# A change to a kernel

A Trainium2 kernel in Tile. Each change is traced through the code before it is run; then its result is given, and at the end why.

## The inputs

From the reference program:

~~~python
D_MODEL = 1024
BATCH = 1
SEQ = 2048
DEPTH = 1
D_MIX = D_MODEL
RWKV_WIDTH = D_MIX // 2
RWKV_HEAD_DIM = 64
RWKV_HEADS = RWKV_WIDTH // RWKV_HEAD_DIM
DECAY_LORA = 64
ICLR_LORA = 64
GATE_LORA = 128
GLA_V_WIDTH = D_MIX - RWKV_WIDTH
GLA_HEADS = 4
GLA_DV = GLA_V_WIDTH // GLA_HEADS
GLA_DK = GLA_DV // 2
GLA_K_WIDTH = GLA_HEADS * GLA_DK
GLA_GATE_LORA = 16
GLA_TAU = 16.0
GLA_CHUNK = 16
N_GROUPS = 4
EXPERTS_PER_GROUP = 8
N_EXPERTS = N_GROUPS * EXPERTS_PER_GROUP
TOP_K = 2
D_EXPERT = 512
MOE_BLOCK = 128
RMS_EPS = 1e-6
RWKV_GN_EPS = 64e-5
RWKV_SPLITS = (RWKV_WIDTH, RWKV_WIDTH, RWKV_WIDTH, DECAY_LORA, DECAY_LORA, ICLR_LORA, ICLR_LORA, GATE_LORA)
GLA_SPLITS = (GLA_K_WIDTH, GLA_K_WIDTH, GLA_V_WIDTH, GLA_GATE_LORA, GLA_GATE_LORA, GLA_V_WIDTH)
RWKV_COLS = sum(RWKV_SPLITS)
D_IN_PROJ = RWKV_COLS + sum(GLA_SPLITS)
kernel_name = 'bidir_hybrid_rwkv7_gla_hmoe'
~~~

The reference program's inputs, by name, type and shape:

~~~text
x: float32 [1, 2048, 1024]
ln1_w: float32 [1, 1024]
w_in: float32 [1, 1024, 3488]
rw_mu: float32 [1, 1920]
rw_w0_f: float32 [1, 512]
rw_w2_f: float32 [1, 64, 512]
rw_w0_b: float32 [1, 512]
rw_w2_b: float32 [1, 64, 512]
rw_a0_f: float32 [1, 512]
rw_a2_f: float32 [1, 64, 512]
rw_a0_b: float32 [1, 512]
rw_a2_b: float32 [1, 64, 512]
rw_g2: float32 [1, 128, 512]
rw_k_k: float32 [1, 512]
rw_k_a: float32 [1, 512]
rw_r_k: float32 [1, 8, 64]
rw_ln_w: float32 [1, 512]
rw_ln_b: float32 [1, 512]
gla_gw2_f: float32 [1, 16, 256]
gla_gb_f: float32 [1, 256]
gla_gw2_b: float32 [1, 16, 256]
gla_gb_b: float32 [1, 256]
gla_norm_w: float32 [1, 512]
w_out: float32 [1, 1024, 1024]
ln2_w: float32 [1, 1024]
moe_w_coarse: float32 [1, 1024, 4]
moe_b_coarse: float32 [1, 4]
moe_w_fine: float32 [1, 1024, 32]
moe_b_fine: float32 [1, 32]
moe_w_gate: float32 [1, 32, 1024, 512]
moe_w_up: float32 [1, 32, 1024, 512]
moe_w_down: float32 [1, 32, 512, 1024]
ln_f_w: float32 [1024]
~~~

## The kernel

This version passes the check below. Parts that the changes do not touch are left out, as marked.

~~~python
import math
from contextlib import ExitStack
import concourse.bass as bass
import concourse.tile as tile
from concourse import mybir
from concourse._compat import with_exitstack
from concourse.masks import make_identity
F32 = mybir.dt.float32
F16 = mybir.dt.float16
F32R = mybir.dt.float32r
I32 = mybir.dt.int32
AF = mybir.ActivationFunctionType
ALU = mybir.AluOpType
AX = mybir.AxisListType
PSUM = bass.MemoryType.PSUM
DRAM = bass.MemoryType.DRAM
T = 2048
D = 1024
NT = T // 128
CH = 64
NCH = T // CH
NP = 4
# ... lines 23 to 29 left out
NV = sum(n for _, n in VECS)
# ... lines 31 to 36 left out
def tile_kernel(ctx, tc, I, out, dbg=None, stop=99):
    nc = tc.nc
    V, S, G, P = nc.vector, nc.scalar, nc.gpsimd, nc.tensor
    dram = ctx.enter_context(tc.tile_pool(name="dram", bufs=1, space=DRAM))
    const = ctx.enter_context(tc.tile_pool(name="const", bufs=1))
# ... lines 42 to 44 left out
    sBG = dram.tile([NT, 128, 2, NP, 128], F32, name="sBG")
    sVT = dram.tile([NT, 128, 512], F32, name="sVT")
    sY = dram.tile([NT, 128, NP, 128], F32, name="sY")
# ... lines 48 to 50 left out
    sGQ = dram.tile([NT, 128, 4, 256], F32, name="sGQ")
    sGV = dram.tile([NT, 128, 512], F32, name="sGV")
    sGL = dram.tile([64, T], F32, name="sGL")
    sGM = dram.tile([128, 4, NT, 2], F32, name="sGM")
    sOG = dram.tile([NT, 128, 4, 128], F32, name="sOG")
    sGO = dram.tile([NT, 128, 512], F32, name="sGO")
    sX2 = dram.tile([NT, 128, D], F32, name="sX2")
# ... lines 58 to 66 left out
    fdec = const.tile([128, 2, NP, NCH + 1], F32, name="fdec")
# ... lines 68 to 90 left out
    for d, s in enumerate("fb"):
# ... lines 92 to 100 left out
        V.tensor_scalar(v, ss, scale, eps, op0=ALU.mult, op1=ALU.add)
        S.activation(y, v, AF.Sqrt)
        V.reciprocal(y, y)
        V.scalar_tensor_tensor(u, y, v, y, op0=ALU.mult, op1=ALU.mult)
        V.tensor_scalar(u, u, -0.5, 1.5, op0=ALU.mult, op1=ALU.add)
        V.tensor_tensor(y, y, u, op=ALU.mult)
# ... lines 107 to 112 left out
    xh = big.tile([128, 8, T], F16, name="xh")
    xl = big.tile([128, 8, T], F16, name="xl")
    def split(wh, wl, src):
        S.activation(wh, src, AF.Copy, scale=SW)
        V.scalar_tensor_tensor(wl, src, SW, wh, op0=ALU.mult, op1=ALU.subtract)
    def weights(c0, wh, wl, n=128):
        for q in range(2):
            wr = wp.tile([128, 4, 128], F32, name="wr", bufs=3)
            nc.sync.dma_start(wr[:, :, :n], I["w_in"][0, q * 512:(q + 1) * 512, c0:c0 + n].rearrange("(k p) c -> p k c", p=128))
            split(wh[:, 4 * q:4 * q + 4, 0:n], wl[:, 4 * q:4 * q + 4, 0:n], wr[:, :, :n])
    def halves(c0, bufs):
        wh = wp.tile([128, 8, 128], F16, name="wh", bufs=bufs)
        wl = wp.tile([128, 8, 128], F16, name="wl", bufs=bufs)
        weights(c0, wh, wl)
        return wh, wl
# ... lines 128 to 138 stand in the diff
            if next(gen, 0) == 0:
                return True
    pr = ExitStack()
    lo = pr.enter_context(pool("lo"))
    pch = pr.enter_context(pool("pch", 3))
    sb = pr.enter_context(pool("sb", 2))
    pm = pr.enter_context(pool("pm", 2, space=PSUM))
    def stream(cts, fin):
        wts = [halves(ct * 128, 4) for ct in cts]
        old = None
        for j in range(5):
            pf, qt = [], []
            for i in range(3):
# ... lines 152 to 158 stand in the diff
                        G.memset(p[:, 0:1], 0.0)
                    else:
                        G.tensor_copy(p[:, 0:1], old[0][i][:, 512:513])
                    pf.append(p)
                    qt.append(q)
                if j > 0:
                    po, qo = old[0][i], old[1][i]
                    if j < 4:
                        G.tensor_copy(po[:, 513:514], pf[i][:, 1:2])
                    else:
                        G.memset(po[:, 513:514], 0.0)
                    s = sb.tile([128, 512], F32, name="s")
                    G.tensor_tensor(s, po[:, 0:512], po[:, 2:514], op=ALU.add)
                    V.scalar_tensor_tensor(qo, s, hm[:, cts[i]:cts[i] + 1], qo, op0=ALU.mult, op1=ALU.add)
                if j < 4:
                    yield
            if j > 0:
                fin(j - 1, old[1])
                yield
# ... lines 178 to 181 left out
    for d, sg in ((0, 1), (1, -1)):
        for hf in range(2):
            rr = slice(64 * hf, 64 * hf + 64)
            for q, base in ((0, -1), (1, 0)):
                G.affine_select(out=mG[d][rr, 64 * q:64 * q + 64], in_=rmask[rr, 0:64], pattern=[[sg, 64]],
# ... lines 187 to 191 left out
    for i, nme in enumerate(("rw_w2_f", "rw_w2_b", "rw_a2_f", "rw_a2_b")):
# ... lines 193 to 199 left out
    def low(j, tiles):
        for i, z in enumerate(tiles[0:2]):
# ... lines 202 to 210 left out
        z = tiles[2]
        S.activation(z, z, AF.Tanh, scale=0.5)
        V.tensor_scalar(z, z, 0.5, 0.5, op0=ALU.mult, op1=ALU.add)
        for pi in range(NP):
            ps = pm.tile([128, 512], F32, name="ms")
            P.matmul(ps, g2[:, pi * 128:(pi + 1) * 128], z, start=True, stop=True)
            gs = sb.tile([128, 512], F32, name="gs")
            S.activation(gs, ps, AF.Copy)
            nc.sync.dma_start(sBG[j * 4:(j + 1) * 4, :, 0, pi, :].rearrange("c p t -> p c t"),
                              gs.rearrange("p (c t) -> p c t", t=128))
    with pool("p0", 2) as p0:
        L0 = stream((12, 13, 14), low)
        l1b = p0.tile([128, D], F32, name="l1b", bufs=1)
        nc.scalar.dma_start(l1b, bass.AP(tensor=I["ln1_w"].tensor, offset=I["ln1_w"].offset, ap=[[0, 128], [1, D]]))
        for t in range(NT):
            xt = p0.tile([128, D], F32, name="xt")
            (nc.sync if t % 2 else nc.scalar).dma_start(xt, I["x"][0, t * 128:(t + 1) * 128, :])
            sq = p0.tile([128, D], F32, name="sq", bufs=1)
            ss = p0.tile([128, 1], F32, name="ss")
            S.activation(sq, xt, AF.Square, accum_out=ss)
            rs = rsqrt(p0, ss, 1.0 / D, 1e-6)
            V.scalar_tensor_tensor(xt, xt, rs, l1b, op0=ALU.mult, op1=ALU.mult)
            o = slice(t * 128, (t + 1) * 128)
            for hf in range(2):
                pt = pm.tile([128, 512], F32, name=f"gr{hf}")
                for k in range(4):
# ... lines 237 to 244 stand in the diff
    def scan_ops(d, pi, bi, r, k, kk, lt):
        o = slice((bi % 2) * 256, (bi % 2) * 256 + 256)
        cs = slice(pi * 128, (pi + 1) * 128)
        c4 = slice(4 * bi, 4 * bi + 4)
        pz = pm.tile([128, 512], F32, name="ms")
        for i in range(2):
            P.matmul(pz[:, 256 * i:256 * i + 256], lwh[:, 2 * i + d, cs], lt[:, 2 * i + d, :], start=True, stop=False)
            P.matmul(pz[:, 256 * i:256 * i + 256], lwl[:, 2 * i + d, cs], lt[0:64, 2 * i + d, :], start=False, stop=True)
        L = sb.tile([128, 256], F32, name="L")
# ... lines 254 to 256 left out
        V.tensor_scalar(L, L, 0.5, 0.5, op0=ALU.mult, op1=ALU.add)
        V.tensor_tensor_scan(L, rmask, L, 0.0, op0=ALU.mult, op1=ALU.add)
# ... lines 259 to 261 left out
        for E, sc in ((EP, -KAP), (EM, KAP)):
            G.memset(E[:, :, 0:1], 1.0)
            S.activation(E[:, :, 1:CH + 1], sp(L), AF.Exp, scale=sc)
        V.tensor_copy(fdec[:, d, pi, bi * 4 + 1:bi * 4 + 5], EP[:, :, CH])
        kd = sb.tile([128, 256], F32, name="kd", bufs=4)
        V.tensor_scalar(kd, ta, hka[:, pi:pi + 1], oka[:, pi:pi + 1], op0=ALU.mult, op1=ALU.add)
        G.tensor_tensor(kd, kd, k[:, o], op=ALU.mult)
        O = sb.tile([128, 4, 4, CH], F32, name="O")
        lo_, hi_ = slice(0, CH), slice(1, CH + 1)
# ... lines 271 to 277 left out
        G.tensor_tensor(O[:, :, ik, :], sp(kd), eb, op=ALU.mult)
# ... lines 279 to 281 left out
    def gram(d, pi, bi, O, go):
        c4 = slice(4 * bi, 4 * bi + 4)
        gt = sa.tile([128, 4, 2, 128], F32, name="gt")
        for hh in range(2):
            rr = slice(64 * hh, 64 * hh + 64)
            pg_ = pm.tile([128, 4, 128], F32, name=f"gr{hh}")
            for c in range(4):
                P.matmul(pg_[:, c, :], O[rr, c, 0:2, :], O[rr, c, 2:4, :], start=True, stop=True)
            V.tensor_tensor(gt[:, :, hh, :], pg_, mG[d][:, None, :].to_broadcast([128, 4, 128]), op=ALU.mult)
        h2 = slice(2 * pi, 2 * pi + 2)
# ... lines 292 to 301 left out
        G.tensor_tensor(bks, O[:, :, 0:2, :].rearrange("p c a t -> p c (a t)"),
                        fdec[:, d, pi, f0:f0 + 4].unsqueeze(2).to_broadcast([128, 4, 128]), op=ALU.mult)
        return bks
    def tokmajor(d, pi, bi, bks):
        c4 = slice(4 * bi, 4 * bi + 4)
# ... lines 307 to 309 left out
        bt = sa.tile([128, 4, 128], F32, name="bt")
        S.activation(bt, pt, AF.Copy)
        nc.sync.dma_start(sBT[d][c4, :, pi, :].rearrange("c p x -> p c x"), bt)
    def inverse(d, pi, go):
        wb = sa.tile([128, 32, 32], F32, name="wb", bufs=1)
        nc.sync.dma_start(wb, sW[pi, d].rearrange("k b (i j) -> (k b) i j", j=32))
        yield
        qb = sa.tile([128, 32, 32], F32, name="qb", bufs=1)
        G.memset(qb, 0.0)
        G.memset(qb.rearrange("p a b -> p (a b)")[:, 0:1024:33], 1.0)
        tb = sa.tile([128, 16 * 16], F32, name="tb", bufs=1)
        if d == 0:
            steps = [(u, slice(0, u), slice(u, 32)) for u in range(31, 0, -1)]
        else:
            steps = [(u, slice(u + 1, 32), slice(0, u + 1)) for u in range(31)]
        for u, ra, ca in steps:
            m, n = ra.stop - ra.start, ca.stop - ca.start
            t_ = tb[:, 0:m * n].rearrange("p (a b) -> p a b", b=n)
            V.tensor_tensor(t_, wb[:, ra, u:u + 1].to_broadcast([128, m, n]), qb[:, u:u + 1, ca].to_broadcast([128, m, n]), op=ALU.mult)
            V.tensor_tensor(qb[:, ra, ca], qb[:, ra, ca], t_, op=ALU.add)
            if u % 7 == 6:
                yield
# ... lines 332 to 336 left out
        for bk in range(2):
            for hh in range(2):
                nc.sync.dma_start(dst[:, 32 * bk:32 * bk + 32, hh, 32 * bk:32 * bk + 32],
                                  qb[64 * bk + hh:64 * bk + 64:2])
        qq = []
        for i in range(2):
# ... lines 343 to 345 left out
            qq.append(z)
        src = (go, qq[0])
        yield
        yield
        for i in range(2):
            yield
            ps = pm.tile([128, 16, 32], F32, name="ms")
            for b in range(16):
                for q in range(4):
                    rr = slice(32 * q, 32 * q + 32)
                    P.matmul(ps[rr, b, :], src[0][rr, b, :], src[1][rr, b, :], start=True, stop=True)
            z = sa.tile([128, 16, 32], F32, name="zo", bufs=1)
            S.activation(z, ps, AF.Copy)
            src = (z, qq[1])
        for q in range(4):
            for hh in range(2):
                nc.sync.dma_start(
                    dst[8 * q:8 * q + 8, 32 * d:32 * d + 32, hh, 32 - 32 * d:64 - 32 * d].rearrange("c i j -> i c j"),
                    src[0][32 * q:32 * q + 32].rearrange("i (c h) j -> i c h j", h=2)[:, :, hh, :])
    G.memset(fdec[:, :, :, 0:1], 1.0)
    ready = {}
    def operands(pi):
        def fin(j, tiles):
            k, r, v = tiles
            s2 = sb.tile([128, 512], F32, name="s")
            S.activation(s2, k, AF.Square, scale=VC("rw_k_k", pi))
            ps = pm.tile([128, 512], F32, name="ms")
            P.matmul(ps, bones, s2, start=True, stop=True)
            nb = sb.tile([128, 512], F32, name="gs")
            V.tensor_scalar(nb, ps, 1e-24, None, op0=ALU.max)
# ... lines 376 to 379 left out
            ps = pm.tile([128, 512], F32, name="ms")
            for q in range(4):
                P.transpose(ps[:, q * 128:(q + 1) * 128], v[:, q * 128:(q + 1) * 128], idf)
            vt = sb.tile([128, 512], F32, name="gs")
            S.activation(vt, ps, AF.Copy)
            nc.scalar.dma_start(sVT[j * 4:j * 4 + 4, :, pi * 128:(pi + 1) * 128].rearrange("t p c -> p t c"),
                                vt.rearrange("p (t c) -> p t c", c=128))
            ready[pi, j] = (k, r, v, kk)
        return stream((4 + pi, pi, 8 + pi), fin)
# ... lines 389 to 395 stand in the diff
            V.tensor_scalar(th, th, nwg[:, h:h + 1], None, op0=ALU.mult)
            nc.sync.dma_start(sOG[j * 4:(j + 1) * 4, :, h, :].rearrange("c p t -> p c t"),
                              th.rearrange("p (c t) -> p c t", t=128))
            yield
    def decay_low():
        wc = wp.tile([128, 8, 128], F16, name="wh", bufs=4)
        weights(1920 + 1024, wc[:, :, 0:32], wc[:, :, 32:64], 32)
        for j in range(4):
            ps = pp.tile([128, 512], F32, name="ip")
# ... lines 405 to 410 stand in the diff
            S.activation(z[0:64], ps[0:64], AF.Copy, scale=IS2)
            nc.sync.dma_start(sGL[:, o], z[0:64])
            yield
    def streams():
        for pi in range(NP):
            yield from operands(pi)
        for h in range(4):
            yield from gate(h)
        yield from decay_low()
# ... lines 420 to 429 stand in the diff
        if d == 0:
            st["lt"] = sb.tile([128, 4, 256], F16, name="lt")
            nc.scalar.dma_start(st["lt"], sLT[bi])
            st["kd"] = []
        k, r, v, kk = ready[pi, bi // 2]
        O, kd = scan_ops(d, pi, bi, r, k, kk, st["lt"])
        st["kd"].append(kd)
        return O
    def bonus(pi, bi, kds):
        k, r, v, kk = ready[pi, bi // 2]
        o = slice((bi % 2) * 256, (bi % 2) * 256 + 256)
        kf, kb = kds
        G.tensor_tensor(kf, kf, kb, op=ALU.add)
        V.scalar_tensor_tensor(kf, kf, VC("rw_r_k", pi), r[:, o], op0=ALU.mult, op1=ALU.mult)
        pb = pm.tile([128, 512], F32, name="ms")
        P.matmul(pb[:, 0:256], bones, kf, start=True, stop=True)
        V.tensor_tensor(kb, pb[:, 0:256], v[:, o], op=ALU.mult)
        nc.scalar.dma_start(sBG[bi * 2:bi * 2 + 2, :, 1, pi, :].rearrange("c p t -> p c t"),
                            kb.rearrange("p (c t) -> p c t", t=128))
    O = first(*units[0])
    for u, (pi, bi, d) in enumerate(units):
        if bi == 0 and d == 0:
            gos.append([sa.tile([128, 16, 32], F32, name=f"go{z}") for z in range(2)])
# ... lines 453 to 468 stand in the diff
    CAP = 160
    NSLOT = 2048 + 128
    wcol = const.tile([128, NT, 2], F32, name="wcol")
    ovl = const.tile([1, 3, 64], I32, name="ovl")
    bcast = lambda a, n: bass.AP(tensor=a.tensor, offset=a.offset, ap=[[0, 128], [1, n]])
    p3 = ExitStack()
    c1 = p3.enter_context(pool("c1"))
    cl = p3.enter_context(pool("cl", 2))
    cw = p3.enter_context(pool("cw", 2))
    ps2 = p3.enter_context(pool("ps2", 2, space=PSUM))
    ps1 = p3.enter_context(pool("ps1", space=PSUM))
    chunk = lambda d, s: s if d == 0 else NCH - 1 - s
    N = [[c1.tile([128, 2, 2, 2, 64], F32, name=f"N{hf}{i}") for i in range(2)] for hf in range(2)]
    for hf in range(2):
        for i in range(2):
            G.memset(N[hf][i], 0.0)
    fcol = lambda d, s: s + 1 if d == 0 else NCH - 1 - s
    cur = {}
    def chain(s):
        last, second = s == NCH - 1, s >= NCH // 2
        ar, gr, bt, uv = [], [], [], []
        for d in range(2):
            c = chunk(d, s)
# ... lines 492 to 494 left out
            ar.append(z)
            z = cl.tile([128, 8, 128], F32, name=f"gr{d}")
            eng.dma_start(z, sG[d][c])
            gr.append(z)
            if not last:
                z = cl.tile([128, 8, 64], F32, name=f"bt{d}")
                eng.dma_start(z, sBT[d][c].rearrange("p q (h k) -> p (q h) k", h=2))
                bt.append(z)
            z = cl.tile([128, 8, 64], F32, name=f"uv{d}")
            G.memset(z[64 * d:64 * d + 64], 0.0)
            eng.dma_start(z[64 - 64 * d:128 - 64 * d], sVT[c // 2, 64 * (c % 2):64 * (c % 2) + 64, :].rearrange("t (h v) -> t h v", v=64))
            uv.append(z)
        if s % 2 == 0:
            cur["y"] = cw.tile([128, 2, NP, 128], F32, name="yt")
            if second:
                cur["l"] = cx.tile([128, 2, NP, 128], F32, name="yl", bufs=2)
                for d in range(2):
# ... lines 512 to 522 stand in the diff
                for d in range(2):
# ... lines 524 to 551 stand in the diff
                    for st_ in range(2):
                        for hh in range(2):
                            h = 4 * hf + 2 * h2 + hh
                            rr = slice(64 * hh, 64 * hh + 64)
                            if st_ == 0:
                                P.matmul(py[rr, d, h2, :], No[:, d, h2, hh, :], ar[d][:, h // 2, 64:128], start=True, stop=False)
                            else:
                                P.matmul(py[rr, d, h2, :], uv[d][:, h, :], gr[d][:, h, 64:128], start=False, stop=True)
            p2 = slice(2 * hf, 2 * hf + 2)
            for d in range(2):
                if second:
# ... lines 563 to 568 stand in the diff
    def post(s):
        yt = cur["y"]
        bg = cx.tile([128, 2, 2, NP * 128], F32, name="bg")
        for d in range(2):
            nc.scalar.dma_start(bg[:, d], sBG[chunk(d, s) // 2].rearrange("p a q t -> p a (q t)"))
        y2 = yt.rearrange("p d q t -> p d (q t)")
        sq = cx.tile([128, 2, 512], F32, name="sq")
        for d in range(2):
            pm = ps2.tile([128, 512], F32, name="ms")
# ... lines 578 to 585 left out
        V.tensor_tensor(y2, y2, sq, op=ALU.mult)
        for pi in range(NP):
            V.tensor_scalar(yt[:, :, pi, :], yt[:, :, pi, :], VC("rw_ln_w", pi), VC("rw_ln_b", pi), op0=ALU.mult, op1=ALU.add)
        for d in range(2):
            G.tensor_tensor(y2[:, d], y2[:, d], bg[:, d, 1], op=ALU.add)
            G.tensor_tensor(y2[:, d], y2[:, d], bg[:, d, 0], op=ALU.mult)
        return yt
    def gla_in():
        with pool("gv", side="right") as gv:
            vh = gv.tile([128, 8, 512], F16, name="vh")
            vl = gv.tile([128, 8, 512], F16, name="vl")
            for c in range(4):
                weights(1920 + 512 + c * 128, vh[:, :, c * 128:(c + 1) * 128], vl[:, :, c * 128:(c + 1) * 128])
# ... lines 599 to 609 stand in the diff
                yield
        with pool("ge", side="right") as ge:
            gw_ = ge.tile([64, 2, 256], F32, name="gw")
            V.memset(gw_, 0.0)
            for z in (0, 32):
                nc.scalar.dma_start(gw_[z:z + 16, 0, :], I["gla_gw2_f"][0])
                nc.scalar.dma_start(gw_[z + 16:z + 32, 1, :], I["gla_gw2_b"][0])
            gmask = ge.tile([128, 512], F32, name="gmask")
            V.memset(gmask, 1.0)
            V.memset(gmask.rearrange("p (c t) -> p c t", t=128)[:, :, 0:1], 0.0)
            cols = [(tl, ai) for tl in range(2) for ai in range(2)]
            wts = [halves(1920 + 256 * ai + 128 * tl, 4) for tl, ai in cols]
            un = [(tl, d) for tl in range(2) for d in range(2)]
            for j in range(4):
                c4 = slice(4 * j, 4 * j + 4)
                gl = ge.tile([64, 512], F32, name="gl")
                nc.sync.dma_start(gl, sGL[:, j * 512:(j + 1) * 512])
                A_ = ge.tile([128, 4, 512], F32, name="A")
                B_ = ge.tile([128, 4, 512], F32, name="B")
                gmx = ge.tile([128, 4, 4, 2], F32, name="gmx", bufs=2)
                for i, (tl, d) in enumerate(un):
# ... lines 631 to 637 left out
                for i, (tl, d) in enumerate(un):
                    a, b = A_[:, i], B_[:, i]
                    G.tensor_tensor(b, b, a, op=ALU.subtract)
# ... lines 641 to 644 left out
                        src = a3
                    else:
                        V.tensor_scalar(gmx[:, i, :, 1], a3[:, :, 127], -1.0, None, op0=ALU.mult)
                        G.tensor_tensor(b, b, a, op=ALU.subtract)
                        src = b3
                    V.tensor_copy(gmx[:, i, :, 0], src[:, :, 63])
                    V.tensor_tensor(b3, src, gmx[:, i, :, 0:1].to_broadcast([128, 4, 128]), op=ALU.subtract)
                    for hh in range(2):
                        nc.sync.dma_start(sGM[64 * d:64 * d + 64, 2 * tl + hh, c4], gmx[64 * hh:64 * hh + 64, i])
# ... lines 654 to 660 stand in the diff
                        for hh in range(2):
                            nc.sync.dma_start(
                                sGQ[c4, 64 * d:64 * d + 64, 2 * tl + hh, ai * 128:ai * 128 + 128].rearrange("c p t -> p c t"),
                                qs[64 * hh:64 * hh + 64, :].rearrange("p (c t) -> p c t", t=128))
                    yield
    pgl = ExitStack()
    def gla():
        gb = pgl.enter_context(pool("gb", side="right"))
        gw = pgl.enter_context(pool("gw", 2, side="right"))
# ... lines 670 to 674 left out
        G.affine_select(out=mF, in_=ones, pattern=[[1, 128]], compare_op=ALU.is_ge, fill=0.0, base=0, channel_multiplier=-1)
        G.affine_select(out=mB, in_=ones, pattern=[[-1, 128]], compare_op=ALU.is_ge, fill=0.0, base=0, channel_multiplier=1)
        gm = gb.tile([128, 4, NT, 2], F32, name="gm")
        gf = gb.tile([128, NT, 4], F32, name="gf")
        St = gb.tile([128, NT, 4, 128], F32, name="St")
        nc.sync.dma_start(gm, sGM)
        gmid, gend = (gm[:, :, :, i].rearrange("p h c -> p c h") for i in range(2))
        lo_, hi_ = slice(0, NT - 1), slice(1, NT)
        f, b = slice(0, 64), slice(64, 128)
        V.memset(gf, 0.0)
        V.tensor_tensor(gf[f, lo_], gmid[f, hi_], gmid[f, lo_], op=ALU.subtract)
        V.tensor_tensor(gf[f, lo_], gf[f, lo_], gend[f, lo_], op=ALU.add)
        V.tensor_tensor(gf[b, hi_], gmid[b, lo_], gmid[b, hi_], op=ALU.subtract)
        V.tensor_tensor(gf[b, hi_], gf[b, hi_], gend[b, lo_], op=ALU.subtract)
        S.activation(gf, gf, AF.Exp, scale=1.0 / 16)
        V.memset(St[f, 0], 0.0)
        V.memset(St[b, NT - 1], 0.0)
        def gla_state(j):
            c = NT - 1 - j
            kt = gw.tile([128, 4, 128], F32, name="w0")
            nc.sync.dma_start(kt[f], sGQ[j, f, :, 128:256])
            nc.sync.dma_start(kt[b], sGQ[c, b, :, 128:256])
            vf = gw.tile([128, 4, 128], F32, name="vf")
            vb = gw.tile([128, 4, 128], F32, name="w3")
            nc.scalar.dma_start(vf, sGV[j].rearrange("p (h v) -> p h v", v=128))
            nc.scalar.dma_start(vb, sGV[c].rearrange("p (h v) -> p h v", v=128))
            pk = gps.tile([128, 4, 128], F32, name="ga")
            for h in range(4):
# ... lines 703 to 708 stand in the diff
                P.matmul(pu[b, h, :], kr[:, h, 64:128], vb[:, h, :], start=True, stop=True)
            tm = gw.tile([128, 4, 128], F32, name="w2")
            V.tensor_tensor(tm[f], pu[f], St[f, j], op=ALU.add)
            V.tensor_tensor(tm[b], pu[b], St[b, c], op=ALU.add)
            G.tensor_tensor(St[f, j + 1], tm[f], gf[f, j].unsqueeze(2).to_broadcast([64, 4, 128]), op=ALU.mult)
            G.tensor_tensor(St[b, c - 1], tm[b], gf[b, c].unsqueeze(2).to_broadcast([64, 4, 128]), op=ALU.mult)
        gl2 = {}
        def gla_out(c):
            if c % 2 == 0:
                gl2["o"] = gw.tile([128, 2, 512], F32, name="o2")
                gl2["r"] = gw.tile([128, 2, 512], F32, name="r2")
            o2, r2 = gl2["o"], gl2["r"]
            qk = gw.tile([128, 4, 256], F32, name="qk")
            nc.sync.dma_start(qk, sGQ[c])
            vt = gw.tile([128, 4, 128], F32, name="vf")
            nc.scalar.dma_start(vt, sGV[c].rearrange("p (h v) -> p h v", v=128))
            pf = gps.tile([128, 4, 128], F32, name="ga")
            pb = gps.tile([128, 4, 128], F32, name="ga")
            for h in range(4):
                P.matmul(pf[:, h, :], qk[f, h, 128:256], qk[f, h, 0:128], start=True, stop=True)
                P.matmul(pb[:, h, :], qk[b, h, 128:256], qk[b, h, 0:128], start=True, stop=True)
            at = gw.tile([128, 4, 128], F32, name="w0")
            ab = gw.tile([128, 4, 128], F32, name="w1")
# ... lines 732 to 737 stand in the diff
                P.matmul(po[:, h, :], St[:, c, h, :], qk[:, h, 0:128], start=False, stop=True)
            po2 = po.rearrange("p h t -> p (h t)")
# ... lines 740 to 745 stand in the diff
            if c % 2 == 1:
                S.activation(r2, r2, AF.Ln)
                S.activation(r2, r2, AF.Exp, scale=-0.5)
                for q in range(2):
                    og = gw.tile([128, 512], F32, name="w3")
                    nc.sync.dma_start(og, sOG[c - 1 + q].rearrange("p h t -> p (h t)"))
                    V.tensor_tensor(o2[:, q], o2[:, q], r2[:, q], op=ALU.mult)
# ... lines 753 to 771 stand in the diff
    cx = p3.enter_context(pool("cx"))
    if stop <= 2:
        nc.sync.dma_start(dbg["sMX"], sGO.rearrange("c p (h t) -> c p h t", h=4))
        p3.close()
        return
    p4 = ExitStack()
    q1 = p4.enter_context(pool("q1", side="right"))
    qs = p4.enter_context(pool("qs", 2, space=PSUM, side="right"))
    woh = q1.tile([128, 8, D], F32R, name="woh")
    wol = q1.tile([128, 8, D], F32R, name="wol")
    with pool("q0", 2, side="right") as q0:
        emp = q0.tile([128, NSLOT // 128 * 32], I32, name="emp")
        G.memset(emp, 4 * T)
        nc.sync.dma_start(sT.rearrange("(p a) e -> p (a e)", p=128), emp)
        for k in range(8):
            wr = q0.tile([128, D], F32, name="wor")
            nc.scalar.dma_start(wr, I["w_out"][0, k * 128:(k + 1) * 128, :])
            S.activation(woh[:, k, :], wr, AF.Copy)
            V.tensor_tensor(wol[:, k, :], wr, woh[:, k, :].bitcast(F32), op=ALU.subtract)
# ... lines 791 to 801 left out
    G.iota(io32, pattern=[[1, 32]], base=0, channel_multiplier=0, allow_small_or_imprecise_dtypes=True)
    idt = q1.tile([128, NT, 2], I32, name="idt")
    G.iota(idt, pattern=[[256, NT], [1, 2]], base=0, channel_multiplier=2)
# ... lines 805 to 807 left out
    G.affine_select(out=trih, in_=oneh, pattern=[[1, 128]], compare_op=ALU.is_ge, fill=0.0, base=-1, channel_multiplier=-1)
# ... lines 809 to 813 left out
    def first_max(src, mx, io, n, w):
        eq = qr.tile([128, GR4, 8], F32, name="eq")[:, :, 0:n]
        V.tensor_tensor(eq, src, mx.unsqueeze(2).to_broadcast([128, GR4, n]), op=ALU.is_lt)
        V.scalar_tensor_tensor(eq, eq, 64.0, io[:, None, 0:n].to_broadcast([128, GR4, n]), op0=ALU.mult, op1=ALU.add)
        ix = qr.tile([128, GR4], F32, name=f"ix{w}")
        V.tensor_reduce(ix, eq, axis=AX.X, op=ALU.min)
        oh = qr.tile([128, GR4, 8], F32, name=f"oh{w}")[:, :, 0:n]
        V.tensor_tensor(oh, io[:, None, 0:n].to_broadcast([128, GR4, n]), ix.unsqueeze(2).to_broadcast([128, GR4, n]), op=ALU.is_equal)
        return oh, ix
    def route(t0, lg):
        bc = lambda z, n: z.unsqueeze(2).to_broadcast([128, GR4, n])
        V.tensor_tensor(lg, lg, brt[:, None, :].to_broadcast([128, GR4, 36]), op=ALU.add)
        c, f = lg[:, :, 0:4], lg[:, :, 4:36]
        cm = qr.tile([128, GR4], F32, name="cm")
        V.tensor_reduce(cm, c, axis=AX.X, op=ALU.max)
        ec = qr.tile([128, GR4, 4], F32, name="ec")
        V.tensor_tensor(ec, c, bc(cm, 4), op=ALU.subtract)
        S.activation(ec, ec, AF.Exp)
        pg = qr.tile([128, GR4], F32, name="pg")
        V.tensor_reduce(pg, ec, axis=AX.X, op=ALU.add)
        og, gi = first_max(c, cm, io32, 4, 0)
        fs4 = qr.tile([128, GR4, 8, 4], F32, name="fs4")
        for j in range(GR4):
            V.tensor_tensor(fs4[:, j], f[:, j].rearrange("p (g e) -> p e g", e=8),
                            og[:, j][:, None, :].to_broadcast([128, 8, 4]), op=ALU.mult)
        fs = qr.tile([128, GR4, 8], F32, name="fs")
        V.tensor_reduce(fs, fs4, axis=AX.X, op=ALU.add)
        m1 = qr.tile([128, GR4], F32, name="m1")
        m2 = qr.tile([128, GR4], F32, name="m2")
        V.tensor_reduce(m1, fs, axis=AX.X, op=ALU.max)
        o1, i1 = first_max(fs, m1, io32, 8, 1)
        V.scalar_tensor_tensor(fs, o1, -3.0e38, fs, op0=ALU.mult, op1=ALU.add)
        V.tensor_reduce(m2, fs, axis=AX.X, op=ALU.max)
        o2, i2 = first_max(fs, m2, io32, 8, 2)
        V.tensor_tensor(m2, m2, m1, op=ALU.subtract)
        S.activation(m2, m2, AF.Exp)
        V.scalar_tensor_tensor(pg, m2, 1.0, pg, op0=ALU.add, op1=ALU.mult)
# ... lines 851 to 853 left out
        for ix in (i1, i2):
            V.scalar_tensor_tensor(ix, gi, 8.0, ix, op0=ALU.mult, op1=ALU.add)
            o = qr.tile([128, GR4, 32], F16, name=f"OH{len(oh)}")
            V.tensor_tensor(o, io32[:, None, :].to_broadcast([128, GR4, 32]), bc(ix, 32), op=ALU.is_equal)
            oh.append(o)
        ob = qr.tile([128, GR4, 32], F16, name="ob")
        V.tensor_tensor(ob, oh[0], oh[1], op=ALU.add)
# ... lines 861 to 867 left out
        for k, ix in enumerate((i1, i2)):
# ... lines 869 to 875 left out
            for j in range(GR4):
                ins = G.indirect_dma_start(out=sTf, out_offset=bass.IndirectOffsetOnAxis(ap=pi_[:, j:j + 1], axis=0),
                                           in_=idt[:, order[t0 + j], k:k + 1], in_offset=None)
                for o in scat:
                    tc.declare_no_dep(ins.ins, o.ins, reason="places of different tokens")
                scat.append(ins)
    order = []
    def outproj(t, yr):
        pos = len(order)
        order.append(t)
        gx = q2.tile([128, 4, 128], F32, name="gx")
        nc.sync.dma_start(gx, sGO[t].rearrange("p (h t) -> p h t", t=128))
        xt = q2.tile([128, D], F32, name="xo")
        nc.scalar.dma_start(xt, I["x"][0, t * 128:(t + 1) * 128, :])
        mh = q2.tile([128, 8, 128], F32R, name="mh")
        ml = q2.tile([128, 8, 128], F32R, name="ml")
        for z, o in ((gx, slice(4, 8)), (yr, slice(0, 4))):
            S.activation(mh[:, o], z, AF.Copy)
            V.tensor_tensor(ml[:, o], z, mh[:, o].bitcast(F32), op=ALU.subtract)
# ... lines 895 to 905 stand in the diff
        ss = q2.tile([128, 1], F32, name="ss")
        S.activation(h2, xt, AF.Square, accum_out=ss)
        rs = rsqrt(q2, ss, 1.0 / D, 1e-6)
        V.scalar_tensor_tensor(h2, xt, rs, l2b, op0=ALU.mult, op1=ALU.mult)
        hh = q2.tile([128, 2, D], F16, name="hh")
        S.activation(hh[:, 0], h2, AF.Copy, scale=SW)
        V.scalar_tensor_tensor(hh[:, 1], h2, SW, hh[:, 0], op0=ALU.mult, op1=ALU.subtract)
        nc.sync.dma_start(sH[t * 128:(t + 1) * 128, :], hh.rearrange("p a d -> p (a d)"))
        hT = q2.tile([128, 8, 128], F32, name="hT", bufs=1)
        for hf in range(2):
            pt = ps2.tile([128, 4, 128], F32, name="ms")
# ... lines 917 to 922 stand in the diff
        if pos % GR4 == 0:
            cur["lg"] = qr.tile([128, GR4, 36], F32, name="lg")
# ... lines 925 to 936 stand in the diff
        V.scalar_tensor_tensor(nbk, cnt, float(CAP + 128 * j), nbk, op0=ALU.is_gt, op1=ALU.add)
    on32 = q1.tile([128, 32], F32, name="on32")
    V.memset(on32, 1.0)
    pend = q1.tile([128, 32], F32, name="pend")
    V.tensor_tensor_scan(pend, on32, nbk, 0.0, op0=ALU.mult, op1=ALU.add)
    iob = q1.tile([128, 64], F32, name="iob")
    G.iota(iob, pattern=[[1, 64]], base=0, channel_multiplier=0, allow_small_or_imprecise_dtypes=True)
    p3.close()
    q3 = p4.enter_context(pool("q3"))
    le = q3.tile([1, 64, 32], F32, name="le")
    V.tensor_tensor(le, pend[0:1, None, :].to_broadcast([1, 64, 32]), iob[0:1, :].unsqueeze(2).to_broadcast([1, 64, 32]), op=ALU.is_le)
# ... lines 948 to 950 left out
    V.tensor_tensor(le, le, nbk[0:1, None, :].to_broadcast([1, 64, 32]), op=ALU.mult)
# ... lines 952 to 955 left out
    V.tensor_copy(ov[:, 2, :], pend[0:1, 31:32].to_broadcast([1, 64]))
# ... lines 957 to 965 left out
    with ExitStack() as p5:
# ... lines 967 to 970 left out
        ms = p5.enter_context(tc.tile_pool(name="ms", bufs=2, space=PSUM))
# ... lines 972 to 986 left out
        for n in range(4):
            G.memset(qtr[32 * n:32 * n + 32, :], n)
        idq = m1_.tile([128, 32], I32, name="idq")
        V.tensor_scalar(idq, idr, 4, None, op0=ALU.mult)
        V.tensor_tensor(idq, idq, qtr.to_broadcast([128, 32]), op=ALU.add)
        sY4 = sYb.rearrange("r (q c) -> (r q) c", q=4)
        ysc = []
        def scatter(dst, ix, src, bound):
            ins = G.indirect_dma_start(out=dst, out_offset=bass.IndirectOffsetOnAxis(ap=ix, axis=0), in_=src, in_offset=None,
# ... lines 996 to 998 left out
            ysc.append(ins)
        def weights_of(e, dyn=False):
            res = []
            for i, (nme, kt) in enumerate((("moe_w_gate", 4), ("moe_w_up", 4), ("moe_w_down", 2))):
                src = I[nme][0, e] if not dyn else I[nme][0, bass.ds(e, 1)].rearrange("o k f -> (o k) f")
                prt = []
                for c in range(2):
                    wr = wq.tile([128, 2048], F32, name="wr")
                    (nc.sync if c else nc.scalar).dma_start(
                        wr.rearrange("p (k f) -> p k f", k=kt),
                        src[c * kt * 128:(c + 1) * kt * 128, :].rearrange("(k p) f -> p k f", p=128))
# ... lines 1010 to 1013 left out
                    prt.append(tuple(z.rearrange("p (k f) -> p k f", k=kt) for z in (wh, wl)))
                res.append(prt)
            return res
        def expert(wts, tk, sc, tk2=None, sc2=None):
            nt = 128 if tk2 is None else 160
            xg = mw.tile([128, 2 * D], F16, name="xg")
            G.indirect_dma_start(out=xg, out_offset=None, in_=sH[:, :], in_offset=bass.IndirectOffsetOnAxis(ap=tk, axis=0))
            if tk2 is not None:
                x2 = mw.tile([32, 2 * D], F16, name="xg2")
                G.indirect_dma_start(out=x2, out_offset=None, in_=sH[:, :], in_offset=bass.IndirectOffsetOnAxis(ap=tk2, axis=0))
# ... lines 1024 to 1036 left out
            for m in range(4):
                pg = ms.tile([128, 2, 160], F32, name="gu")
                for i in range(2):
                    j = 0
                    for a, hf in ((0, 0), (0, 1), (1, 0)):
                        for k in range(8):
                            P.matmul(pg[:, i, 0:nt], wts[i][k // 4][a][:, k % 4, m * 128:(m + 1) * 128], hT[:, hf, k, 0:nt],
# ... lines 1044 to 1052 left out
            for n in range(2):
                pd = ms.tile([128, 512], F32, name="dn")
                j = 0
                for a, b in ((ah, 0), (al, 0), (ah, 1)):
                    for m in range(4):
                        P.matmul(pd, a[:, m, 0:128], wts[2][m // 2][b][:, m % 2, n * 512:(n + 1) * 512], start=(j == 0), stop=(j == 11))
# ... lines 1059 to 1062 left out
            if tk2 is not None:
                pd = ms.tile([128, 256], F32, name="dr", bufs=1)
                j = 0
                for a, b in ((ah, 0), (al, 0), (ah, 1)):
                    for m in range(4):
                        for n in range(4):
                            P.matmul(pd[32 * n:32 * n + 32, :], a[:, m, 128:160], wts[2][m // 2][b][:, m % 2, n * 256:(n + 1) * 256],
# ... lines 1070 to 1085 left out
    with tc.tile_pool(name="f1", bufs=1) as f1, tc.tile_pool(name="f2", bufs=3) as f2:
        lfb = f1.tile([128, D], F32, name="lfb")
        nc.scalar.dma_start(lfb, bcast(I["ln_f_w"], D))
        for t in range(NT):
            xt = f2.tile([128, D], F32, name="xf")
            nc.scalar.dma_start(xt, sX2[t])
            yt = f2.tile([128, 2, D], F32, name="yf")
            nc.sync.dma_start(yt, sYb[t * 256:(t + 1) * 256, :].rearrange("(p k) d -> p k d", k=2))
            V.scalar_tensor_tensor(xt, yt[:, 0], wcol[:, order.index(t), 0:1], xt, op0=ALU.mult, op1=ALU.add)
            V.scalar_tensor_tensor(xt, yt[:, 1], wcol[:, order.index(t), 1:2], xt, op0=ALU.mult, op1=ALU.add)
            ss = f2.tile([128, 1], F32, name="sf")
            S.activation(yt[:, 0], xt, AF.Square, accum_out=ss)
# ... lines 1098 to 1105 left out
def kernel(**inputs):
# ... lines 1107 to 1109 left out
    from concourse import mybir as _mybir
    from concourse.bass_utils import run_bass_kernel_spmd as _run
# ... lines 1112 to 1118 left out
    for i, (shape, dtype) in enumerate(_OUTS):
        dt = _mybir.dt.from_np(_np.dtype(dtype))
        outs.append(nc.dram_tensor(f"out_{i}_dram", shape, dt, kind="ExternalOutput").ap())
# ... lines 1122 to 1125 left out
~~~

## The check

Each version is built for the chip and then run in the instruction-level simulator with its race detector on. The run must end, and the outputs must be finite and agree with the reference within bounds. A version can fail by a data race, a semaphore race, a deadlock, NaN or inf, wrong values, a read of memory that it has not written, or a refusal by the build. The simulator fills memory that was never written with NaN and refuses most reads of bytes that still belong to an earlier tile. Tile gives a tile its slot at its first write; tiles of one tag take their slots in the order in which the code first writes them, while other ready work may be reordered; a deadlock over slots is found when the kernel is built.

## Change 1, to the kernel above

~~~diff
--- before.py
+++ after.py
@@ -128,11 +128,11 @@
     def block(wt, j):
         ps = pp.tile([128, 512], F32, name="ip")
         o = slice(j * 512, (j + 1) * 512)
-        i = 0
-        for w, xx in ((wt[0], xh), (wt[0], xl), (wt[1], xh)):
+        for i, (w, xx) in enumerate(((wt[0], xh), (wt[0], xl), (wt[1], xh))):
             for k in range(8):
-                P.matmul(ps, w[:, k, :], xx[:, k, o], start=(i == 0), stop=(i == 23))
-                i += 1
+                P.matmul(ps, w[:, k, :], xx[:, k, o], start=(i + k == 0), stop=(i == 2 and k == 7))
+            if i < 2:
+                yield
         return ps
     def pull(gen, n=1):
         for _ in range(n):
@@ -152,7 +152,7 @@
                 if j < 4:
                     p = lo.tile([128, 514], F32, name=f"pf{i}", bufs=2)
                     q = pch.tile([128, 512], F32, name=f"ch{i}")
-                    ps = block(wts[i], j)
+                    ps = yield from block(wts[i], j)
                     S.activation(p[:, 1:513], ps, AF.Copy, scale=IS2)
                     S.activation(q, ps, AF.Identity, scale=oms[:, cts[i]:cts[i] + 1])
                     if j == 0:
@@ -237,8 +237,8 @@
                     c = (hf * 4 + k) * 128
                     P.transpose(pt[:, k * 128:(k + 1) * 128], xt[:, c:c + 128], idf)
                 split(xh[:, hf * 4:hf * 4 + 4, o], xl[:, hf * 4:hf * 4 + 4, o], pt.rearrange("p (k t) -> p k t", t=128))
-            if t % 4 == 3:
-                pull(L0, 3 if t == 3 else 4)
+            if t > 2:
+                pull(L0, 2 + t % 2)
         for _ in L0:
             pass
     sa = pr.enter_context(pool("sa", 2))
@@ -389,7 +389,7 @@
     def gate(h):
         wt = halves(1920 + 1056 + h * 128, 4)
         for j in range(4):
-            ps = block(wt, j)
+            ps = yield from block(wt, j)
             th = sb.tile([128, 512], F32, name="gs")
             S.activation(th, ps, AF.Tanh, scale=0.5 * IS2)
             V.scalar_tensor_tensor(th, th, 1.0, ps, op0=ALU.add, op1=ALU.mult)
@@ -405,6 +405,7 @@
             o = slice(j * 512, (j + 1) * 512)
             for k in range(8):
                 P.matmul(ps[0:64], wc[:, k, 0:64], xh[:, k, o], start=(k == 0), stop=False, skip_group_check=True)
+            yield
             for k in range(8):
                 P.matmul(ps[0:32], wc[:, k, 0:32], xl[:, k, o], start=False, stop=(k == 7), skip_group_check=True)
             z = sb.tile([128, 512], F32, name="gs")
@@ -420,10 +421,9 @@
     gos, inv = [], []
     A = streams()
     def fill(u):
-        pull(A, 1)
         for g in [g for u0, g in inv if u0 <= u]:
-            pull(g, 1)
-    pull(A, 8)
+            pull(g)
+    pull(A, 21)
     units = [(pi, bi, d) for pi in range(NP) for bi in range(8) for d in range(2)]
     st = {}
     def first(pi, bi, d):
@@ -453,16 +453,21 @@
         kds = st["kd"]
         if u + 1 < len(units):
             On = first(*units[u + 1])
+        pull(A)
         bks = gram(d, pi, bi, O, gos[pi][d])
         if d == 1:
             bonus(pi, bi, kds)
+        pull(A)
         fill(u)
         tokmajor(d, pi, bi, bks)
+        if d == 0:
+            pull(A)
         O = On
         if bi == 7 and d == 1:
             inv += [(u + 1 + 7 * z, inverse(z, pi, gos[pi][z])) for z in range(2)]
     for u in range(len(units), len(units) + 20):
         fill(u)
+        pull(A, 2)
     for _ in A:
         pass
     pr.close()
@@ -512,11 +517,10 @@
                     nc.scalar.dma_start(cur["l"][:, d], sY[chunk(d, s) // 2])
         yt = cur["y"]
         col = lambda d: slice(64 * (chunk(d, s) % 2), 64 * (chunk(d, s) % 2) + 64)
-        for hf in range(2):
-            heads = range(4 * hf, 4 * hf + 4)
-            No, Nn = N[hf][s % 2], N[hf][(s + 1) % 2]
+        def state_out(hf):
+            No = N[hf][s % 2]
             px = ps2.tile([128, 4, 64], F32, name="xu")
-            for h in heads:
+            for h in range(4 * hf, 4 * hf + 4):
                 for d in range(2):
                     P.matmul(px[64 * d:64 * d + 64, h % 4, :], ar[d][:, h // 2, 0:64],
                              No[:, d, (h // 2) % 2, h % 2, :], start=True, stop=False)
@@ -524,28 +528,34 @@
                     P.matmul(px[64 * d:64 * d + 64, h % 4, :], gr[d][:, h, 0:64], uv[d][:, h, :], start=False, stop=True)
             xs = cw.tile([128, 4, 64], F32, name="xs")
             S.activation(xs, px, AF.Copy)
+            return xs
+        def solve(hf, xs):
             pu = ps2.tile([128, 4, 64], F32, name="xu")
-            for h in heads:
+            for h in range(4 * hf, 4 * hf + 4):
                 for d in range(2):
                     br = slice(64 * d, 64 * d + 64)
                     P.matmul(pu[br, h % 4, :], gr[d][br, h, 0:64], xs[br, h % 4, :], start=True, stop=True)
             S.activation(uv[0][0:64, 4 * hf:4 * hf + 4, :], pu[0:64], AF.Copy)
             V.tensor_copy(uv[1][64:128, 4 * hf:4 * hf + 4, :], pu[64:128])
-            if not last:
-                tn = cw.tile([128, 2, 2, 64], F32, name="tn")
-                for d in range(2):
-                    for hh in range(2):
-                        rr = slice(64 * hh, 64 * hh + 64)
-                        G.tensor_tensor(tn[rr, d], No[rr, d, :, hh, :],
-                                        fdec[rr, d, 2 * hf:2 * hf + 2, fcol(d, s)].unsqueeze(2).to_broadcast([64, 2, 64]), op=ALU.mult)
-                pn = ps1.tile([128, 2, 2, 64], F32, name="pn")
-                for d in range(2):
-                    for h in heads:
-                        rr = slice(64 * (h % 2), 64 * (h % 2) + 64)
-                        P.matmul(pn[rr, d, (h // 2) % 2, :], bt[d][:, h, :], uv[d][:, h, :], start=True, stop=True)
+        def decayed(hf):
+            tn = cw.tile([128, 2, 2, 64], F32, name="tn")
+            for d in range(2):
                 for hh in range(2):
                     rr = slice(64 * hh, 64 * hh + 64)
-                    V.tensor_tensor(Nn[rr, :, :, hh, :], tn[rr], pn[rr], op=ALU.add)
+                    G.tensor_tensor(tn[rr, d], N[hf][s % 2][rr, d, :, hh, :],
+                                    fdec[rr, d, 2 * hf:2 * hf + 2, fcol(d, s)].unsqueeze(2).to_broadcast([64, 2, 64]), op=ALU.mult)
+            return tn
+        def update(hf, tn):
+            pn = ps1.tile([128, 2, 2, 64], F32, name="pn")
+            for d in range(2):
+                for h in range(4 * hf, 4 * hf + 4):
+                    rr = slice(64 * (h % 2), 64 * (h % 2) + 64)
+                    P.matmul(pn[rr, d, (h // 2) % 2, :], bt[d][:, h, :], uv[d][:, h, :], start=True, stop=True)
+            for hh in range(2):
+                rr = slice(64 * hh, 64 * hh + 64)
+                V.tensor_tensor(N[hf][(s + 1) % 2][rr, :, :, hh, :], tn[rr], pn[rr], op=ALU.add)
+        def outputs(hf):
+            No = N[hf][s % 2]
             py = ps1.tile([128, 2, 2, 64], F32, name="py")
             for d in range(2):
                 for h2 in range(2):
@@ -563,6 +573,21 @@
                     V.tensor_tensor(yt[:, d, p2, col(d)], py[:, d], cur["l"][:, d, p2, col(d)], op=ALU.add)
                 else:
                     S.activation(yt[:, d, p2, col(d)], py[:, d], AF.Copy)
+        xs, tn = [], []
+        for hf in range(2):
+            xs.append(state_out(hf))
+            yield
+        for hf in range(2):
+            solve(hf, xs[hf])
+            if not last:
+                tn.append(decayed(hf))
+            yield
+        for hf in range(2):
+            if not last:
+                update(hf, tn[hf])
+                yield
+            outputs(hf)
+            yield
         if s % 2 == 1 and not second:
             for d in range(2):
                 nc.sync.dma_start(sY[chunk(d, s) // 2], yt[:, d])
@@ -599,11 +624,11 @@
             for t in range(NT):
                 o = slice(t * 128, (t + 1) * 128)
                 ps = pp.tile([128, 512], F32, name="ip")
-                i = 0
-                for xx, w in ((xh, vh), (xl, vh), (xh, vl)):
+                for i, (xx, w) in enumerate(((xh, vh), (xl, vh), (xh, vl))):
                     for kt in range(8):
-                        P.matmul(ps, xx[:, kt, o], w[:, kt, :], start=(i == 0), stop=(i == 23))
-                        i += 1
+                        P.matmul(ps, xx[:, kt, o], w[:, kt, :], start=(i + kt == 0), stop=(i == 2 and kt == 7))
+                    if i < 2:
+                        yield
                 vs = gv.tile([128, 512], F32, name="vs", bufs=2)
                 S.activation(vs, ps, AF.Copy, scale=IS2)
                 nc.scalar.dma_start(sGV[t], vs)
@@ -654,7 +679,7 @@
                 S.activation(A_, B_, AF.Exp, scale=1.0 / 16)
                 S.activation(B_, B_, AF.Exp, scale=-1.0 / 16)
                 for n, (tl, ai) in enumerate(cols):
-                    ps = block(wts[n], j)
+                    ps = yield from block(wts[n], j)
                     for d in range(2):
                         qs = ge.tile([128, 512], F32, name="qs", bufs=4)
                         V.scalar_tensor_tensor(qs, ps, IS2 * (1.0 if ai else 0.125), (A_, B_)[ai][:, 2 * tl + d], op0=ALU.mult, op1=ALU.mult)
@@ -703,6 +728,7 @@
                 P.transpose(pk[:, h, :], kt[:, h, :], idf)
             kr = gw.tile([128, 4, 128], F32, name="w1")
             S.activation(kr, pk, AF.Copy)
+            yield
             pu = gps.tile([128, 4, 128], F32, name="ga")
             for h in range(4):
                 P.matmul(pu[f, h, :], kr[:, h, 0:64], vf[:, h, :], start=True, stop=True)
@@ -732,6 +758,7 @@
             V.tensor_tensor(at, pf, mF[:, None, :].to_broadcast([128, 4, 128]), op=ALU.mult)
             V.tensor_tensor(ab, pb, mB[:, None, :].to_broadcast([128, 4, 128]), op=ALU.mult)
             G.tensor_tensor(at, at, ab, op=ALU.add)
+            yield
             po = gps.tile([128, 4, 128], F32, name="ga")
             for h in range(4):
                 P.matmul(po[:, h, :], vt[:, h, :], at[:, h, :], start=True, stop=False)
@@ -740,6 +767,7 @@
             sq = gw.tile([128, 512], F32, name="w2")
             S.activation(sq, po2, AF.Square)
             S.activation(o2[:, c % 2], po2, AF.Copy)
+            yield
             pv = gps.tile([128, 512], F32, name="ga")
             P.matmul(pv, ones, sq, start=True, stop=True)
             V.tensor_scalar(r2[:, c % 2], pv, 1.0 / 128, 1e-6, op0=ALU.mult, op1=ALU.add)
@@ -753,19 +781,21 @@
                     G.tensor_tensor(o2[:, q], o2[:, q], og, op=ALU.mult)
                 nc.scalar.dma_start(sGO[c - 1:c + 1].rearrange("c p x -> p c x"), o2)
         for j in range(NT - 1):
-            gla_state(j)
+            yield from gla_state(j)
             yield
         for j in range(NT):
-            gla_out(j)
+            yield from gla_out(j)
             yield
     def beside():
         yield from gla_in()
         pxs.close()
         yield from gla()
     F = beside()
+    n = 0
     for s in range(NCH // 2):
-        chain(s)
-        pull(F, 4)
+        for _ in chain(s):
+            n += 1
+            pull(F, 2 if n % 2 else 1)
     for _ in F:
         pass
     pgl.close()
@@ -895,11 +925,10 @@
         ks = list(range(4, 8)) + list(range(4))
         for n in range(2):
             ps = qs.tile([128, 512], F32, name="po")
-            i = 0
-            for a, w in ((mh, woh), (ml, woh), (mh, wol)):
-                for k in ks:
-                    P.matmul(ps, a[:, k, :], w[:, k, n * 512:(n + 1) * 512], start=(i == 0), stop=(i == 23))
-                    i += 1
+            for i, (a, w) in enumerate(((mh, woh), (ml, woh), (mh, wol))):
+                for j, k in enumerate(ks):
+                    P.matmul(ps, a[:, k, :], w[:, k, n * 512:(n + 1) * 512], start=(i + j == 0), stop=(i == 2 and j == 7))
+                yield
             V.tensor_tensor(xt[:, n * 512:(n + 1) * 512], ps, xt[:, n * 512:(n + 1) * 512], op=ALU.add)
         nc.sync.dma_start(sX2[t], xt)
         h2 = q2.tile([128, D], F32, name="h2", bufs=1)
@@ -917,6 +946,7 @@
             for k in range(4):
                 P.transpose(pt[:, k, :], h2[:, (hf * 4 + k) * 128:(hf * 4 + k + 1) * 128], idf)
             S.activation(hT[:, hf * 4:hf * 4 + 4, :], pt, AF.Copy)
+        yield
         pl_ = ps2.tile([128, 36], F32, name="ms")
         for k in range(8):
             P.matmul(pl_, hT[:, k, :], wrt[:, k, :], start=(k == 0), stop=(k == 7))
@@ -925,12 +955,20 @@
         V.tensor_copy(cur["lg"][:, pos % GR4, :], pl_)
         if pos % GR4 == GR4 - 1:
             route(pos - GR4 + 1, cur["lg"])
+    def tiles():
+        while len(order) < NT:
+            if todo:
+                yield from outproj(*todo.pop(0))
+            yield
+    todo, B = [], tiles()
     for s in range(NCH // 2, NCH):
-        chain(s)
+        for _ in chain(s):
+            pull(B)
         if s % 2:
             yt = post(s)
-            for d in range(2):
-                outproj(chunk(d, s) // 2, yt[:, d])
+            todo += [(chunk(d, s) // 2, yt[:, d]) for d in range(2)]
+    for _ in B:
+        pass
     nbk = q1.tile([128, 32], F32, name="nbk")
     V.memset(nbk, 0.0)
     for j in range((T - CAP + 127) // 128):
~~~

### Trace

1. The diff, hunk by hunk.
 - `block` becomes a generator: two yields inside one 24-matmul group on a `pp` tile "ip".
 - `stream` takes `ps = yield from block(...)`; tags `pf`, `ch`, `ip`.
 - The pull schedule for `L0` goes from 3 or 4 pulls at every fourth tile to `2 + t % 2` pulls at every `t > 2`; reads `xh`, `xl`.
 - `gate` and `decay_low`: yields added; tags `gs`, `ip`.
 - Unit loop: `pull(A, 21)`, then two or three pulls of `A` per unit; `fill` pulls only the inverses; `ready` and the `ch` slots are concerned.
 - `chain` is cut into `state_out`, `solve`, `decayed`, `update`, `outputs`; tags `xu`, `xs`, `tn`, `pn`, `py`.
 - `gla_in`, `gla_state`, `gla_out`: yields inside; tags `ip`, `ga`, `w0` to `w3`.
 - `outproj` becomes a generator drawn by `tiles()` through `todo`; tags `po`, `ms`, `yt`.

2. Accumulation flags in `block`. `start=(i + k == 0)` holds only at i=0, k=0; `stop=(i == 2 and k == 7)` only at the 24th matmul. Could work traced at a yield clear the group's bits? The Trainium skill's PSUM page says `first_mm` clears bits in the whole 2 KiB bank over the quadrants written. A [128, 512] F32 tile fills a bank, so groups in other tiles are in other banks. `gla_in` and `outproj` use the same arithmetic (`i + kt`, `i + j`). Closed by the tile's 2048 bytes per partition.

3. Yields of `stream`. For j < 4 each i gives two yields in `block` and one at `if j < 4: yield`, so three i give 9. For j > 0, `fin(j - 1, ...)` and one more yield follow. Hence j=0 gives 9, j=1, 2, 3 give 10 each, and j=4 gives 1: 40 in all. `next` in `pull` runs to the next yield, so pull 10 resumes after the ninth yield, enters j=1, i=0 and traces the first eight matmuls of `block(wts[0], 1)`.

4. Is `xh` written before those matmuls? The writer is `split(xh[:, hf * 4:hf * 4 + 4, o], ...)` with `o = slice(t * 128, (t + 1) * 128)`. The reader is `xx[:, k, o]` with `o = slice(j * 512, (j + 1) * 512)`. Block j therefore needs tiles 4j to 4j+3.
 First trips: t=3 pulls 3 (total 3), t=4 pulls 2 (5), t=5 pulls 3 (8), t=6 pulls 2 (10).
 Pull 10 falls at t=6. Its matmuls read columns 512 to 1023 of `xh`. Tiles 4, 5 and 6 have written 512 to 895; columns 896 to 1023 belong to tile 7, whose `split` is traced in the next trip.

5. Could an unseen yield shift the count? The j=0 path is visible apart from the few lines after the `fin` yield. The old constants fit three yields there (`3 if t == 3 else 4`), which is 9 after the change. The later constants also fit: `pull(A, 21)` leaves 19 pulls before the first `ready[1, 0]` is needed, counted from 40, exactly as step 6 finds. So the count stands.
 Middle trip: t=7 to 10 add 3+2+3+2, total 20; j=2 begins at pull 20, so at t=10 it reads tile 11 early. The next quartet reaches 30 at t=14 and reads tile 15 early. The excess of one recurs at all three boundaries.
 Does Tile repair this? It tracks dependencies in traced order: the later `split` of tile 7 becomes a write after the read. The matmul is thus ordered before the write it needs. `xh` is allocated once and its columns 896 to 1023 have no earlier writer in the printed code, so they hold the NaN fill. Column 384 to 511 of `ps` for block 1 becomes NaN, and `S.activation(p[:, 1:513], ps, ...)` carries it to `low`. The failure is certain on any schedule.

6. `ready` in the unit loop. Entries appear at pulls 40pi+19, +29, +39, +40. A pair of units makes 3+2=5 pulls. `first` for (pi, bi, 0) is traced one unit earlier, so 21+40pi+5bi−2 = 40pi+19+5bi pulls are done. For bi=0, 2, 4, 6 that is 19, 29, 39, 49 against 19, 29, 39, 40. Each lookup succeeds, three of them with nothing to spare. `units[0]` has 21 pulls against 19.

7. Do the three `ch` slots get overwritten too soon, or wait for a later reader? Tile (0,3) is first written at pull 32, and takes the slot of (0,0). Totals after units 0 to 3 are 24, 26, 29, 31; `bonus` of unit 3 comes between pulls 30 and 31, and pull 32 is in unit 4. Tile (1,0) starts at pull 43 in unit 8, after the `bonus` of unit 7. Tiles (1,1) and (1,2) start at 52 and 62, in units 12 and 16, after units 11 and 15. Every writer is traced after the last reader.

8. `chain`. Tag `xu` has two slots: px0, px1, pu0, pu1; pu0 waits only for the `xs` copy of px0. `xs` and `tn` have two slots and two live tiles each. `state_out(hf)` reads `uv` for its four heads before `solve(hf)` overwrites their zero half, and the other half's heads are disjoint. `update` writes N index (s+1)%2 while `outputs` reads s%2. Closed by those indices.

9. The delayed `outproj`. It yields 6+1 times and `tiles` once, so 8 pulls each; a chain yields 8, or 6 at s=31. Two chains give 16 pulls for two tiles. The second tile's read of `yr` is at pull 9, in chain s+3, whereas the `yt` slot is wanted again at chain s+4. After s=31, `for _ in B` drains what remains, and `order` reaches 16. No slot cycle appears.

10. `gla_state` and `gla_out` keep their internal order in one generator; `chain` uses other pools, so their added yields alter interleaving only.

11. Forecast: the pull count before tile 7 is one too many, and the first projection block of j=1 multiplies never-written `xh` columns. Steps 6 to 9 found nothing earlier or competing. The poison shows as NaN in the matmul's result; a report naming the unwritten read itself is the nearest alternative.

Verdict before the run: it produces NaN or inf (chance of passing: 3 in 100).

### Result

The version read memory that it had not written, or went out of bounds.

~~~text
RuntimeError: Attempt to read data for sbuf tensor xh_145 (id: 19) accessed memory that's partially uninitialized
~~~

## Trying a fix

Steps 4 and 5 already found this: the tensor `xh_145` in the message is `xh`, and "partially uninitialized" fits step 4's columns 896 to 1023, read by the tenth pull at t=6 before tile 7's `split`. `2 + t % 2` must allow at most nine pulls there.

~~~diff
--- before.py
+++ after.py
@@ -239,5 +239,5 @@
                 split(xh[:, hf * 4:hf * 4 + 4, o], xl[:, hf * 4:hf * 4 + 4, o], pt.rearrange("p (k t) -> p k t", t=128))
             if t > 2:
-                pull(L0, 2 + t % 2)
+                pull(L0, 3 if t % 4 == 3 else 2)
         for _ in L0:
             pass
~~~

Totals become 9, 18 and 27 after t=6, 10 and 14, within the bounds 9, 19 and 29. Pulls 10, 20 and 30 fall at t=7, 11 and 15, each after that tile's `split`; the closing loop drains the rest. The first bound has no slack, so one yield miscounted would fail again. Later code never ran, and the reworked chain and delayed projection could still hide a fault, though steps 6 to 9 hold. Chance of passing: 88 in 100.

The patched version passed the check.

The pass confirms that the patch cures the fault: pulls 10, 20 and 30 now follow the `split` each needs. It gives up only the third pull at t=5, 9 and 13, so ten of the forty pulls, not seven, are left to the closing loop. "One yield miscounted would fail again" holds only for a yield too few; one more would only delay pull 10. The other hunks ran only together, and the patched version was not run on a chip.

## Why change 1 failed

The rule is the code's producer order: Tile orders accesses as traced, so a write traced after a read waits for it and cannot supply it. The old code kept that order by pulling only after whole quartets (`if t % 4 == 3:`), and then only the 3 or 4 yields that the quartet's block gave. A chip would be harmed: the code makes the product use columns not yet holding their tile (not run).

The trace in hindsight. The order was foreseen rightly, the predicted form was not: the run stopped at the read, before any NaN arose. Step 4 decided it, on step 3's count; both recount, as do the later early reads in step 5. Step 11 is false in "The poison shows as NaN in the matmul's result", and step 5 in "Column 384 to 511 of `ps` for block 1 becomes NaN" and "carries it to `low`": the simulator refused the read, which step 11 gave only as the nearest alternative.

Step 5 passed over the left-out lines after the `fin` yield by fitting constants. The pass at j=0 likely goes through them as well, since `old` has to be set there, so the count of nine rests on no yield standing in them. The failing run bears that out: with one more yield, pull 10 would have stopped before the matmuls of j=1. The conclusions of steps 6 to 9 apply unchanged to the patched version, which passed.

To carry over. When yields are added inside a generator that is pulled beside its producer, or its pulls are spread anew, recount the yields per block and list the running pull total against the tiles written at each boundary, since one pull too many traces the reader before its writer.
